# A change to a kernel

A Trainium2 kernel in raw Bass. Each change is traced through the code before it is run; then its result is given, and at the end why.

## The inputs

From the reference program:

~~~python
D_MODEL = 1024
BATCH = 1
SEQ = 1024
DEPTH = 1
DEC_BATCH = 8
DEC_SEQ = 8
PAST_LEN = 8192
PAGE_SIZE = 128
EPS = 1e-6
CONV_W = 4
LRU_WIDTH = D_MODEL
LRU_BLOCKS = 16
LRU_BLOCK = LRU_WIDTH // LRU_BLOCKS
LRU_C = 8.0
GLA_HEADS = 4
GLA_DK = D_MODEL // (2 * GLA_HEADS)
GLA_DV = D_MODEL // GLA_HEADS
GLA_RANK = 16
GLA_TAU = 16.0
GLA_CHUNK = 64
SSD_HEADS = 16
SSD_HEADDIM = D_MODEL // SSD_HEADS
SSD_WIDTH = SSD_HEADS * SSD_HEADDIM
SSD_GROUPS = 2
SSD_STATE = 64
SSD_CHUNK = 64
SSD_CONV_CH = SSD_WIDTH + 2 * SSD_GROUPS * SSD_STATE
MEM_TOKENS = 256
XA_HEADS = 4
XA_HD = D_MODEL // XA_HEADS
D_FF = 256 * (-(-(8 * D_MODEL) // (3 * 256)))
N_BRANCH = 3
IN_SIZES = (LRU_WIDTH, LRU_WIDTH,
            GLA_HEADS * GLA_DK, GLA_HEADS * GLA_DK, GLA_HEADS * GLA_DV, GLA_HEADS * GLA_DV, GLA_RANK,
            SSD_WIDTH, SSD_CONV_CH, SSD_HEADS,
            N_BRANCH * D_MODEL)
N_IN = sum(IN_SIZES)
kernel_name = 'hybrid_lru_gla_ssd_decoder_step'
~~~

The reference program's inputs, by name, type and shape:

~~~text
x_prompt: float32 [1, 1024, 1024]
x_sample: float32 [8, 8, 1024]
mem_prompt: float32 [1, 256, 1024]
state_lru_h: float32 [1, 8, 1024]
state_lru_conv: float32 [1, 8, 3, 1024]
state_gla_S: float32 [1, 8, 4, 128, 256]
state_ssd_h: float32 [1, 8, 16, 64, 64]
state_ssd_conv: float32 [1, 8, 3, 1280]
cache_mem_k: float32 [1, 8, 256, 4, 256]
cache_mem_v: float32 [1, 8, 256, 4, 256]
norm_mix: float32 [1, 1024]
w_in: float32 [1, 1024, 10528]
lru_conv_w: float32 [1, 4, 1024]
lru_conv_b: float32 [1, 1024]
lru_wa: float32 [1, 16, 64, 64]
lru_ba: float32 [1, 1024]
lru_wx: float32 [1, 16, 64, 64]
lru_bx: float32 [1, 1024]
lru_lambda: float32 [1, 1024]
w_lru_out: float32 [1, 1024, 1024]
gla_w_alpha: float32 [1, 16, 512]
gla_b_alpha: float32 [1, 512]
gla_norm: float32 [1, 256]
w_gla_out: float32 [1, 1024, 1024]
ssd_conv_w: float32 [1, 4, 1280]
ssd_conv_b: float32 [1, 1280]
ssd_dt_bias: float32 [1, 16]
ssd_a_log: float32 [1, 16]
ssd_d: float32 [1, 16]
ssd_norm: float32 [1, 1024]
w_ssd_out: float32 [1, 1024, 1024]
w_mix_out: float32 [1, 1024, 1024]
norm_xattn: float32 [1, 1024]
norm_mem: float32 [1, 1024]
w_xq: float32 [1, 1024, 1024]
w_xk: float32 [1, 1024, 1024]
w_xv: float32 [1, 1024, 1024]
w_xo: float32 [1, 1024, 1024]
norm_ffn: float32 [1, 1024]
w_ffn_gate: float32 [1, 1024, 2816]
w_ffn_up: float32 [1, 1024, 2816]
w_ffn_down: float32 [1, 2816, 1024]
norm_final: float32 [1024]
~~~

## The kernel

This version passes the check below. Parts that the changes do not touch are left out, as marked.

~~~python
from contextlib import ExitStack
import concourse.bass as bass
from concourse import mybir
F32 = mybir.dt.float32
F32R = mybir.dt.float32r
ALU = mybir.AluOpType
ACT = mybir.ActivationFunctionType
AX_X = mybir.AxisListType.X
P = 128
D = 1024
DT = D // P
LP = 1024
# ... lines 13 to 15 left out
T = LP + TS
TT = LP // P
GROUPS = [(0, 384), (384, 384), (768, 320)]
# ... lines 19 to 22 left out
SH, HD, NS = 16, 64, 64
# ... lines 24 to 31 left out
SLOTS = 3
GELU_C = 0.7978845608028654
C_LX, C_LG, C_Q, C_K, C_V, C_R, C_LOW = 0, 1024, 2048, 2560, 3072, 4096, 5120
C_Z, C_XBC, C_DT, C_GATE = 5136, 6160, 7440, 7456
R_CONV, R_H0, R_CW, R_CB, R_BA, R_BX, R_LAM = 0, 24, 32, 36, 37, 38, 39
R_NMIX, R_NX, R_NFFN, R_NFIN, R_NMEM, R_NSSD, R_GLA, NROW = 40, 41, 42, 43, 44, 45, 46, 47
Q_CONV, Q_CW, Q_CB, QROW = 0, 24, 28, 29
def plan():
    w, jobs = [], ["pk0", "pk1"]
    def banks(name, n=len(GROUPS)):
        jobs.extend(f"{name}:{g}" for g in range(n))
    def use(tiles, *names, n=len(GROUPS)):
        for name in names:
            banks(name, n)
        if len(tiles) == 2 and len(w) % SLOTS == SLOTS - 1:
            tiles = tiles[::-1]
        w.extend((*tile, f"{names[-1]}:{n - 1}") for tile in tiles)
    for c in range(TT + 1):
        banks(f"xt{c}", 2)
    def out_jobs(b, name):
        for t in range(DT):
            if b < 2 or t:
                use([("in", C_GATE + b * D + t * P)], f"og{b}_{t}")
            use([(name, t * P)], f"ob{b}_{t}")
    for t in range(DT):
        use([("in", C_LX + t * P)], f"lx{t}")
        use([("in", C_LG + t * P)], f"lg{t}")
        if t == 0:
# ... lines 60 to 67 stand in the diff
        banks(f"ga{h}")
        use([("in", C_Q + h * P)], f"gq{h}")
        use([("in", C_K + h * P)], f"gk{h}")
        for v in range(2):
            use([("in", C_R + h * DV + v * P)], f"gr{h}_{v}")
        use([("in", C_V + h * DV), ("in", C_V + h * DV + P)], f"gv{h}", n=5)
        banks(f"gt{h}")
        for c in range(TT + 1):
            banks(f"go{h}_{c}")
    out_jobs(1, "gla_out")
    jobs.append("dtt")
    for t in range(CT):
        use([("in", C_XBC + t * P)], f"sx{t}")
        if t:
            banks(f"st{t - 1}")
    for t in range(DT):
        use([("in", C_Z + t * P)], f"sz{t}")
        banks(f"zt{t - 1}" if t else "qt")
    banks(f"zt{DT - 1}")
    banks("ss0", 2)
    banks("ss1", 2)
    for q in range(2 * TT):
        banks(f"sy{q}")
# ... lines 91 to 100 left out
    use([("in", C_GATE + 2 * D)], "og2_0")
    out_jobs(2, "ssd_out")
    for t in range(DT):
        use([("mix", t * P)], f"mx{t}")
        if t in (4, 5):
            banks(f"mt{t - 4}", 2)
    for t in range(DT):
        use([("xk", t * P)], f"mk{t}", n=1)
# ... lines 109 to 112 left out
    for t in range(DT):
        use([("xv", t * P)], f"mv{t}", n=1)
# ... lines 115 to 119 left out
    for t in range(DT):
        use([("xq", t * P)], f"xq{t}")
# ... lines 122 to 129 left out
    for t in range(DT):
        use([("xo", t * P)], f"xo{t}")
    banks("fn")
    for c in range(FC + 1):
        for i in range(2 if c < FC else 0):
            use([("fg", (2 * c + i) * P)], f"fg{c}_{i}")
            use([("fu", (2 * c + i) * P)], f"fu{c}_{i}")
        for i in range(2 if c else 0):
            use([("fd", (c - 1, i))], *(f"fd{c - 1}_{t}" for t in range(4 * i, 4 * i + 4)))
# ... lines 139 to 141 left out
WLIST, JOBS = plan()
RING = 6
JOB = {name: n for n, name in enumerate(JOBS)}
STEP = {name: n + 1 for n, name in enumerate(("eps", "sc", "nb", "dt_raw", "dt_done", "h_zero", "dab", "cz"))}
STEP |= {name: n + 1 for n, name in enumerate(("lam_exp", "dt_exp", "yi", "mem_std"))}
FIRST_W = {}
for _n, _tile in enumerate(WLIST):
    FIRST_W.setdefault(_tile[:2], _n)
def build(nc, ins, outs):
    I, O = ins, outs
    ctx = ExitStack()
    with ctx:
# ... lines 154 to 158 left out
        arena = sb("arena", [P, (4 * DT * T) + SLOTS * DT * P + 8])
        def at(name, shape, dt, offset):
            return nc.alloc_sbuf_tensor_at(name, shape, dt, offset=base + offset)
        HALF = 4 * DT * T
        Hh = at("Hh", [P, DT, T], F32R, 0)
        Hl = at("Hl", [P, DT, T], F32R, HALF)
# ... lines 165 to 175 left out
        Wh = sb("Wh", [P, SLOTS, DT, P], F32R)
        Wr = at("Wr", [P, SLOTS, DT, P], F32, 4 * HALF)
        Wl = at("Wl", [P, SLOTS, DT, P], F32R, 4 * HALF)
# ... lines 179 to 199 left out
        def wk(i, n=WT, off=0):
            return WK[:, i * WT + off:i * WT + off + n]
# ... lines 202 to 258 left out
        merged = nc.dram_tensor("merged", (3, DT, P, T), F32, kind="Internal").ap()
        dt_scr = nc.dram_tensor("dt_scr", (SH, T), F32, kind="Internal").ap()
        x_scr = nc.dram_tensor("x_scr", ((TT + 1) * P, D), F32, kind="Internal").ap()
        z_scr = nc.dram_tensor("z_scr", ((TT + 1) * P, D), F32, kind="Internal").ap()
        ps_ready = [sem(f"ps_ready{i}") for i in range(RING)]
        ps_free = [sem(f"ps_free{i}") for i in range(RING)]
        w_loaded = [sem(f"w_loaded{i}") for i in range(SLOTS)]
# ... lines 266 to 276 left out
        NW = len(WLIST)
        def ready(eng, name):
            n = JOB[name]
            eng.wait_ge(ps_ready[n % RING], n // RING + 1)
        def read(eng, name):
            n = JOB[name]
            eng.wait_ge(ps_free[n % RING], n // RING + 1)
# ... lines 284 to 287 left out
        def branch_done(eng, b):
            if b == 0:
                eng.wait_ge(S("y_lo"), DT)
            elif b == 1:
# ... lines 292 to 298 left out
        def bank(name):
            return PS[:, JOB[name] % RING]
        def done(ins, name):
            ins.then_inc(ps_ready[JOB[name] % RING], 1)
        def freed(ins, name):
            ins.then_inc(ps_free[JOB[name] % RING], 1)
        n_stores = [0]
        sems = {}
        def S(name):
            if name not in sems:
                sems[name] = sem(name)
            return sems[name]
        def seqs(ap):
            return ap[:, LP:T].rearrange("p (b l) -> p b l", b=NB)
        def bc(ap, n):
            return ap.unsqueeze(2).broadcast_to([ap.shape[0], ap.shape[1], n])
        def mid(ap, n):
            return ap.unsqueeze(1).broadcast_to([ap.shape[0], n, ap.shape[1]])
        block = ctx.enter_context(nc.Block())
        @block.sync
        def _(sp):
            src = {"in": "w_in", "lru_out": "w_lru_out", "gla_out": "w_gla_out", "ssd_out": "w_ssd_out",
                   "mix": "w_mix_out", "xk": "w_xk", "xv": "w_xv", "xq": "w_xq", "xo": "w_xo",
                   "fg": "w_ffn_gate", "fu": "w_ffn_up"}
            for n, (kind, col, _) in enumerate(WLIST):
                if n >= SLOTS:
                    ready(sp, WLIST[n - SLOTS][2])
                if kind == "fd":
                    c, half = col
# ... lines 328 to 333 stand in the diff
        @block.gpsimd
        def _(pool):
            chain = [0]
            def link(ins):
                chain[0] += 1
                ins.then_inc(masks, 1)
                pool.wait_ge(masks, chain[0])
            def select(tile, compare, pattern, base, cm, fill=0.0):
                link(pool.affine_select(out=tile, in_=tile, pattern=pattern, compare_op=compare, fill=fill,
                                        base=base, channel_multiplier=cm))
            GE = ALU.is_ge
            link(pool.memset(ident[:], 0.0))
            select(ident[:], ALU.not_equal, [[-1, P]], 0, 1, 1.0)
            for tile in (ones, m_le, m_gt, m_ch, s_le, s_gt, seqcol, seqm):
                link(pool.memset(tile[:], 1.0))
            link(pool.memset(rmask, 1.0))
            select(m_le[:], GE, [[1, P]], 0, -1)
            select(m_gt[:], GE, [[-1, P]], -1, 1)
            select(m_ch[:], GE, [[1, P]], 0, -1)
            ch = m_ch[:].rearrange("p (a c) -> p a c", a=2)
            select(ch, GE, [[-GCH, 2], [0, GCH]], 0, 1)
            sl = s_le[:].rearrange("p (b c) -> p b c", b=NB)
            select(sl, GE, [[LS, NB], [1, LS]], 0, -1)
            select(sl, GE, [[-LS, NB], [0, LS]], 0, 1)
            sg = s_gt[:].rearrange("p (b c) -> p b c", b=NB)
            select(sg, GE, [[-LS, NB], [-1, LS]], -1, 1)
            select(sg, GE, [[LS, NB], [0, LS]], LS - 1, -1)
            select(seqcol[:], GE, [[-LS, NB]], 0, 1)
            select(seqcol[:], GE, [[LS, NB]], LS - 1, -1)
            select(seqm[:], GE, [[-LS, NB], [1, TS]], 0, 0)
            select(seqm[:], GE, [[LS, NB], [-1, TS]], LS - 1, 0)
            link(pool.memset(rmask[:, 0:LP].rearrange("p (a c) -> p a c", c=GCH)[:, :, 0:1], 0.0))
            link(pool.memset(seqs(rmask)[:, :, 0:1], 0.0))
            assert chain[0] == NMASK, chain[0]
            splits = [0]
# ... lines 369 to 374 stand in the diff
                    pool.tensor_tensor(Wl[:, n % SLOTS], Wr[:, n % SLOTS], Wh[:, n % SLOTS].bitcast(F32),
                                       ALU.subtract).then_inc(w_split, 1)
                splits[0] = max(splits[0], end)
            split_to(FIRST_W["in", C_Z + 7 * P] + 1 + SLOTS)
            def weight_x(q, part=None):
                c, g = divmod(q, 2)
                n = P if c < TT else TS
                dt = DTK[0:n, 0, c, :]
                x = pairs(wk(3)[0:n, g * 512:(g + 1) * 512])
                def per_head(ap):
                    ap = ap[0:n, 8 * g:8 * g + 8].rearrange("p (k a) -> p k a", a=2)
                    return ap.unsqueeze(3).broadcast_to([n, 4, 2, HD])
                if part != "skip":
                    pool.wait_ge(S(f"xs_in{g}"), 16 * (c + 1))
                    pool.wait_ge(S("wj"), c + 1)
                if part != "skip" and c < TT:
                    if q >= 2:
                        ready(pool, f"sy{q - 2}:0")
                    pool.tensor_tensor(XW(q).rearrange("p k (a d) -> p k a d", a=2), x, per_head(WJ(c)), ALU.mult)
                elif part != "skip":
                    dst = pairs(wk(5)[0:TS, g * 512:(g + 1) * 512])
                    pool.tensor_tensor(dst, x, per_head(WJ(c)), ALU.mult).then_inc(S("wx2"), 1)
                if part != "state":
# ... lines 398 to 415 left out
        def _(pe):
            def project_group(name, w, g, Rh, Rl, last=True):
                t0, n = GROUPS[g]
                free_bank(pe, f"{name}:{g}")
                for k in range(DT):
                    for i, (L, R) in enumerate(((Wh, Rh), (Wh, Rl), (Wl, Rh))):
                        mm = pe.matmul(bank(f"{name}:{g}")[:, 0:n], L[:, w % SLOTS, k, :], R[:, k, t0:t0 + n],
# ... lines 423 to 426 left out
            def project(name, w, Rh, Rl):
                pe.wait_ge(w_split, w + 1)
                for g in range(len(GROUPS)):
                    project_group(name, w, g, Rh, Rl)
            def project_by_tile(names, w, by_tile):
                pe.wait_ge(w_split, w + 2)
                for name in names:
                    for g in range(len(GROUPS)):
                        free_bank(pe, f"{name}:{g}")
                for k in range(DT):
                    pe.wait_ge(S(by_tile[0]), by_tile[1] + k + 1)
                    for j, name in enumerate(names):
                        for i, (L, R) in enumerate(((Wh, Hh), (Wh, Hl), (Wl, Hh))):
                            for g, (t0, n) in enumerate(GROUPS):
                                mm = pe.matmul(bank(f"{name}:{g}")[:, 0:n], L[:, (w + j) % SLOTS, k, :],
# ... lines 442 to 445 left out
            def project_tokens(name, w, Ah=Hh, Al=Hl):
                pe.wait_ge(w_split, w + 2)
                slots = slice(w % SLOTS, w % SLOTS + 2) if w % SLOTS < SLOTS - 1 else slice(0, SLOTS, SLOTS - 1)
                for c in range(TT + 1):
# ... lines 450 to 452 left out
                    for k in range(DT):
                        for i, (A, W) in enumerate(((Ah, Wh), (Al, Wh), (Ah, Wl))):
# ... lines 455 to 470 left out
            def fp32_all(name, lhsT, rhs):
                for g, (t0, n) in enumerate(GROUPS):
# ... lines 473 to 475 left out
            def out_jobs(b, kind):
                for t in range(DT):
                    if b < 2 or t:
                        project(f"og{b}_{t}", FIRST_W["in", C_GATE + b * D + t * P], Hh, Hl)
                    if t == 0:
                        branch_done(pe, b)
                    project(f"ob{b}_{t}", FIRST_W[kind, t * P], Yh, Yl)
# ... lines 483 to 488 left out
                mm = turn(bank("pk1")[:, k * QROW:(k + 1) * QROW], WK[0:QROW, WT + k * P:WT + (k + 1) * P], QROW)
            done(mm, "pk1")
            for c in range(TT + 1):
                n = P if c < TT else TS
                pe.wait_ge(S("x_scaled"), c + 1)
                for k in range(DT):
                    if k % 4 == 0:
                        free_bank(pe, f"xt{c}:{k // 4}")
                    mm = turn(bank(f"xt{c}:{k // 4}")[:, (k % 4) * P:(k % 4) * P + n],
                              wk(5 + c % 2)[0:n, k * P:(k + 1) * P], n)
                    if k % 4 == 3:
                        done(mm, f"xt{c}:{k // 4}")
            pe.wait_ge(w_split, 2)
            for g in range(len(GROUPS)):
                pe.wait_ge(S("h_lo"), min(3 * g + 3, TT + 1))
                for w, name in enumerate(("lx0", "lg0")):
                    project_group(name, w, g, Hh, Hl)
            for t in range(DT):
                if t:
                    project(f"lx{t}", FIRST_W["in", C_LX + t * P], Hh, Hl)
                    project(f"lg{t}", FIRST_W["in", C_LG + t * P], Hh, Hl)
                if t == 0:
                    pe.wait_ge(S("wax"), 64)
# ... lines 512 to 519 stand in the diff
                    free_bank(pe, f"lt:{k // 4}")
                mm = turn(bank(f"lt:{k // 4}")[0:36, (k % 4) * P:(k % 4 + 1) * P], CB[:, k, :], P)
                if k % 4 == 3:
                    done(mm, f"lt:{k // 4}")
            out_jobs(0, "lru_out")
            V = WK[:, 6 * WT:8 * WT].rearrange("p (c v) -> p c v", c=TT + 1)
            KEt = wk(1).rearrange("p (c d) -> p c d", c=TT + 1)
            QT, KT = wk(0)[:, 0:T], wk(4)[:, 0:T]
            def log_gates(h):
                read(pe, "low:2")
                pe.wait_ge(S(f"wal{h % 2}"), 16 * (h // 2 + 1))
                fp32_all(f"ga{h}", CB[0:16].rearrange("p k c -> p (k c)")[:, h % 2 * P:h % 2 * P + P], wk(3)[0:16])
            log_gates(0)
            for h in range(GH):
                A = [YA[:, i] for i in (2 * h, 2 * h + 1, DT + 2 * h, DT + 2 * h + 1)]
                project(f"gq{h}", FIRST_W["in", C_Q + h * P], Hh, Hl)
                project(f"gk{h}", FIRST_W["in", C_K + h * P], Hh, Hl)
                for v in range(2):
                    project(f"gr{h}_{v}", FIRST_W["in", C_R + h * DV + v * P], Hh, Hl)
                wv = min(FIRST_W["in", C_V + h * DV], FIRST_W["in", C_V + h * DV + P])
                project_tokens(f"gv{h}", wv)
                pe.wait_ge(S("ke"), h + 1)
                turn_tile(f"gt{h}", A[0])
                att = lambda c: A[1][:, c % 2 * P:c % 2 * P + P]
# ... lines 544 to 599 left out
                        pe.matmul(bank(f"{name}:0")[0:n, 0:DV], att(c)[0:n, 0:n], V[0:n, c, :], start=True, stop=False,
                                  skip_group_check=True)
                        pe.wait_ge(S("kem"), h + 1)
                        for b in range(NB):
                            e = h * 24 + 16 + b
                            pe.wait_ge(S("s_upd"), e - 1)
                            mm = pe.matmul(PM[:, 0, 0:256] if b % 2 == 0 else bank(f"{name}:2")[:, 0:256], KEm[:, b, :],
                                           V[0:TS, c, :], start=True, stop=True)
                            if b < NB - 1:
                                mm.then_inc(S("ds"), 1)
                            else:
                                done(mm, f"{name}:2")
                            gla_state_in(pe, h, b)
                            mm = pe.matmul(bank(f"{name}:0")[0:n, 0:DV], QZ[:, b, :], Sb(b), start=False,
                                           stop=(b == NB - 1), skip_group_check=True)
                            if b < NB - 1:
                                mm.then_inc(S("sb_int"), 1)
                    done(mm, f"{name}:0")
                    if c:
                        turn_o(c - 1)
                if h + 1 < GH:
                    log_gates(h + 1)
                turn_o(TT)
# ... lines 623 to 629 stand in the diff
                mm = turn(bank("dtt")[0:n, c * SH:(c + 1) * SH], wk(6)[0:SH, c * P:c * P + n], SH)
            done(mm, "dtt")
            for t in range(CT):
                project(f"sx{t}", FIRST_W["in", C_XBC + t * P], Hh, Hl)
                if t:
                    pe.wait_ge(S("s_act"), t)
                    turn_tile(f"st{t - 1}", wk(4) if t - 1 < DT else bT)
            for t in range(DT + 1):
                if t < DT:
                    project(f"sz{t}", FIRST_W["in", C_Z + t * P], Hh, Hl)
                if t:
                    read(pe, f"sz{t - 1}:2")
                    turn_tile(f"zt{t - 1}", wk(3 + (t - 1) % 2))
                else:
                    pe.wait_ge(S("sconv"), CT)
                    for k in range(CT):
                        if k % 4 == 0:
                            free_bank(pe, f"qt:{k // 4}")
                        mm = turn(bank(f"qt:{k // 4}")[0:27, (k % 4) * P:(k % 4 + 1) * P], CQ[:, k, :], P)
                        if k % 4 == 3 or k == CT - 1:
                            done(mm, f"qt:{k // 4}")
            def sums(c):
                n = P if c < TT else TS
# ... lines 653 to 774 left out
            project("og2_0", FIRST_W["in", C_GATE + 2 * D], Hh, Hl)
# ... lines 776 to 778 left out
            def sum_up(i, name):
                for g, (t0, n) in enumerate(GROUPS):
# ... lines 781 to 793 left out
            def project_memory(name, w):
# ... lines 795 to 797 left out
                for k in range(DT):
                    for i, (L, R) in enumerate(((Wh, MNh), (Wh, MNl), (Wl, MNh))):
                        mm = pe.matmul(bank(name)[:, 0:M], L[:, w % SLOTS, k, :], R[:, k, :],
# ... lines 801 to 809 left out
            for t in range(DT):
                name, w = f"mx{t}", FIRST_W["mix", t * P]
                pe.wait_ge(w_split, w + 1)
                if t == 0:
                    for g in range(3):
                        free_bank(pe, f"mx0:{g}")
                    for k in range(DT):
                        pe.wait_ge(S("mi_lo"), k + 1)
                        for i, (L, R) in enumerate(((Wh, Hh), (Wh, Hl), (Wl, Hh))):
                            for g, (t0, n) in enumerate(GROUPS):
                                pe.matmul(bank(f"mx0:{g}")[:, 0:n], L[:, w % SLOTS, k, :], R[:, k, t0:t0 + n],
                                          start=(k == 0 and i == 0), stop=False, skip_group_check=True)
                for g in range(3):
                    if t:
                        project_group(name, w, g, Hh, Hl, last=False)
# ... lines 825 to 834 left out
            for t in range(DT):
                project_memory(f"mk{t}", FIRST_W["xk", t * P])
# ... lines 837 to 840 left out
            for t in range(DT):
                if t == 4:
                    read(pe, "vt0:1")
                project_memory(f"mv{t}", FIRST_W["xv", t * P])
# ... lines 845 to 849 left out
            project_by_tile(("xq0", "xq1"), FIRST_W["xq", 0], ("nrm_lo", 0))
            for t in range(2, DT):
                project(f"xq{t}", FIRST_W["xq", t * P], Hh, Hl)
# ... lines 853 to 949 left out
            for t in range(DT):
                project(f"xo{t}", FIRST_W["xo", t * P], Hh, Hl)
            sum_up(1, "fn")
            for c in range(FC + 1):
                if c < FC:
                    if c == 0:
                        project_by_tile(("fg0_0", "fu0_0"), FIRST_W["fg", 0], ("nrm_lo", DT))
                    for i in range(1 if c == 0 else 0, 2):
                        for kind in ("fg", "fu"):
                            project(f"{kind}{c}_{i}", FIRST_W[kind, (2 * c + i) * P], Hh, Hl)
                if c:
                    e = c - 1
                    pe.wait_ge(S("f_lo"), 2 * c)
                    for t in range(DT):
                        name = f"fd{e}_{t}"
                        w = FIRST_W["fd", (e, t // 4)]
                        pe.wait_ge(w_split, w + 1)
                        for g, (t0, n) in enumerate(GROUPS):
                            free_bank(pe, f"{name}:{g}")
                            for k in range(2):
                                for i, (L, R) in enumerate(((Wh, Fh), (Wh, Fl), (Wl, Fh))):
                                    lhsT = L[:, w % SLOTS].rearrange("p (k a) m -> p k (a m)", k=2)[:, k, t % 4 * P:(t % 4 + 1) * P]
# ... lines 972 to 991 left out
        def _(act):
# ... lines 993 to 999 left out
            def all_groups(name, dst, func, bias=0.0, scale=1.0):
                for g, (t0, n) in enumerate(GROUPS):
# ... lines 1002 to 1004 left out
                for g in range(len(GROUPS)):
# ... lines 1006 to 1009 left out
            def out_jobs(b):
# ... lines 1011 to 1038 left out
                for k in range(DT):
# ... lines 1040 to 1043 left out
                    act.activation(Hh[:, k], MI(k), ACT.Copy).then_inc(S("mi_hi"), 1)
# ... lines 1045 to 1048 left out
            for row, name, n in ((R_CW, "lru_conv_w", CW), (R_CB, "lru_conv_b", 1), (R_BA, "lru_ba", 1),
# ... lines 1050 to 1052 left out
                src = I[name][0] if n > 1 else I[name]
                act.dma_start(wk(0)[row:row + n, 0:D], src).then_inc(packs, 16)
            act.dma_start(wk(0)[R_NFIN:R_NFIN + 1, 0:D], I["norm_final"].unsqueeze(0)).then_inc(packs, 16)
            act.dma_start(wk(0)[R_CONV:R_CONV + NB * HIST, 0:D],
                          I["state_lru_conv"][0].rearrange("b k f -> (b k) f")).then_inc(packs, 16)
            act.dma_start(wk(0)[R_H0:R_H0 + NB, 0:D], I["state_lru_h"][0]).then_inc(packs, 16)
            act.dma_start(wk(0)[R_GLA:R_GLA + 1, 0:GH * DK], I["gla_b_alpha"]).then_inc(packs, 16)
            act.dma_start(wk(0)[R_GLA:R_GLA + 1, GH * DK:GH * DK + DV], I["gla_norm"]).then_inc(packs, 16)
            pq = WK[:, WT:WT + SCC]
            act.dma_start(pq[Q_CONV:Q_CONV + NB * HIST],
                          I["state_ssd_conv"][0].rearrange("b k f -> (b k) f")).then_inc(packs, 16)
            act.dma_start(pq[Q_CW:Q_CW + CW], I["ssd_conv_w"][0]).then_inc(packs, 16)
            act.dma_start(pq[Q_CB:Q_CB + 1], I["ssd_conv_b"]).then_inc(packs, 16)
            for i, name in enumerate(("lru_wa", "lru_wx")):
                blocks = I[name][0].rearrange("(t two) i j -> two i t j", two=2)
# ... lines 1068 to 1070 left out
            def load_x(c):
# ... lines 1072 to 1074 left out
                x = I["x_prompt"][0, c * P:c * P + n] if c < TT else I["x_sample"].rearrange("b l f -> (b l) f")
# ... lines 1076 to 1078 left out
            def split_x(c):
# ... lines 1080 to 1082 left out
                act.activation(Hh[:, :, c * P:c * P + n],
                               wk(7)[:, 0:DT * n].rearrange("p (k t) -> p k t", k=DT), ACT.Copy).then_inc(S("h_hi"), 1)
# ... lines 1085 to 1110 left out
            for t in range(DT):
# ... lines 1112 to 1116 left out
                for g, (t0, n) in enumerate(GROUPS):
                    np_ = min(n, LP - t0)
                    ready(act, f"{name}:{g}")
                    ins = act.activation(xin_p[:, HIST + t0:HIST + t0 + np_], bank(f"{name}:{g}")[:, 0:np_], ACT.Copy)
                    if g < 2:
                        freed(ins, f"{name}:{g}")
                ins = act.activation(xin_s[:, :, HIST:], bank(f"{name}:2")[:, LP - 768:T - 768]
                                     .rearrange("p (b l) -> p b l", b=NB), ACT.Copy)
                freed(ins, f"{name}:2")
                if t:
                    act.wait_ge(S("y_lo"), t)
                all_groups(f"lg{t}", wk(5), ACT.Copy)
                act.activation(wk(6)[:, 0:T], wk(5)[:, 0:T], ACT.Square).then_inc(S("g_sq"), 1)
                if t == 0:
                    act.wait_ge(S("dve_step"), STEP["sc"])
                all_groups(f"lr{t}", wk(2), ACT.Tanh, bias=SC[:, t, 1:2], scale=0.5)
                link(act.activation(wk(3)[:, 0:T], wk(2)[:, 0:T], ACT.Tanh, bias=SC[:, t, 0:1], scale=SC[:, t, 0:1]))
                act.activation(wk(2)[:, 0:T], wk(2)[:, 0:T], ACT.Exp, bias=NSC[:, t:t + 1],
                               scale=NSC[:, t:t + 1]).then_inc(S("a"), 1)
                all_groups(f"li{t}", wk(4), ACT.Tanh, bias=SC[:, t, 2:3], scale=0.5)
                act.wait_ge(S("g_inner"), t + 1)
                act.activation(wk(6)[:, 0:T], wk(6)[:, 0:T], ACT.Tanh, scale=GELU_C).then_inc(S("g_tanh"), 1)
                act.wait_ge(S("u_var"), t + 1)
                act.activation(wk(3)[:, 0:T], wk(3)[:, 0:T], ACT.Sqrt, scale=0.25).then_inc(S("u_mult"), 1)
# ... lines 1141 to 1153 stand in the diff
            for a in range(2):
                read(act, f"lt:{a}")
            store(O["p_lru_conv"][0, 0], wk(2)[0:3, 0:D])
            store(O["s_lru_conv"][0].rearrange("b k f -> (b k) f"), wk(2)[3:27, 0:D])
            store(O["p_lru_h"][0:1, 0, :], wk(2)[27:28, 0:D])
            store(O["s_lru_h"][0], wk(2)[28:36, 0:D])
            def load_alpha(h):
                if h >= 2:
                    ready(act, f"ga{h - 2}:2")
                act.dma_start(CB[0:16].rearrange("p k c -> p (k c)")[:, h % 2 * P:h % 2 * P + P],
                              I["gla_w_alpha"][0, :, h * P:(h + 1) * P]).then_inc(S(f"wal{h % 2}"), 16)
            load_alpha(0)
            load_alpha(1)
            out_jobs(0)
            for t in range(DT - 2, DT):
                sum_stored(act, 0, t)
            act.wait_ge(S("m_new"), DT)
            V = WK[:, 6 * WT:8 * WT].rearrange("p (c v) -> p c v", c=TT + 1)
            KEt = wk(1).rearrange("p (c d) -> p c d", c=TT + 1)
            RS = [wk(2)[:, 0:T], wk(5)[:, 0:T]]
            act.wait_ge(S("dt_put"), 16)
            for h in range(GH):
                A = [YA[:, i] for i in (2 * h, 2 * h + 1, DT + 2 * h, DT + 2 * h + 1)]
                on = lambda c: A[1][:, 256 + c % 2 * DV:256 + (c % 2 + 1) * DV]
# ... lines 1178 to 1182 left out
                for g, (t0, n) in enumerate(GROUPS):
# ... lines 1184 to 1199 left out
                for v in range(2):
                    for g, (t0, n) in enumerate(GROUPS):
# ... lines 1202 to 1205 left out
                for b in range(3):
                    act.dma_start(Sb(b), I["state_gla_S"][0, b, h]).then_inc(S(f"sb_in{b}"), 16)
                for a in range(5):
                    name = f"gv{h}:{a}"
                    ready(act, name)
                    if a < 4:
                        ins = act.activation(V[:, 2 * a:2 * a + 2].rearrange("p c v -> p (c v)"), bank(name), ACT.Copy)
                    else:
                        ins = act.activation(V[0:TS, 8], bank(name)[0:TS, 0:DV], ACT.Copy)
                    freed(ins, name)
                for a in range(3):
                    name = f"gt{h}:{a}"
                    ready(act, name)
                    if a < 2:
                        ins = act.activation(KEt[:, 4 * a:4 * a + 4].rearrange("p c d -> p (c d)"), bank(name), ACT.Copy)
                    else:
                        ins = act.activation(KEt[0:TS, 8], bank(name)[0:TS, 0:P], ACT.Copy)
# ... lines 1223 to 1225 left out
                for c in range(TT + 1):
# ... lines 1227 to 1229 left out
                    if c == TT:
                        act.wait_ge(S("s_upd"), h * 24 + 16)
                        act.dma_start(O["p_gla_S"][0, 0, h], St(0)).then_inc(S("gs_put"), 16)
                        for b in range(NB):
                            act.wait_ge(S("s_upd"), h * 24 + 17 + b)
                            act.dma_start(O["s_gla_S"][0, b, h], So(b)).then_inc(S(f"sb_put{b % 2}"), 16)
                            if b + 3 < NB:
                                act.wait_ge(S("sb_int"), h * 7 + b + 1)
                                act.dma_start(Sb(b), I["state_gla_S"][0, b + 3, h]).then_inc(S(f"sb_in{b % 3}"), 16)
# ... lines 1239 to 1248 left out
                for v in range(2):
                    act.activation(Yh[:, 2 * h + v], RS[v], ACT.Copy).then_inc(S("gy_hi"), 1)
            branch_done(act, 1)
            act.dma_start(wk(6)[0:SH, 0:T], dt_scr).then_inc(S("dt_in"), 16)
            act.dma_start(DTB, I["ssd_dt_bias"].broadcast_to([P, SH])).then_inc(S("dt_in"), 16)
            act.dma_start(ALOG, I["ssd_a_log"].broadcast_to([P, SH])).then_inc(S("dt_in"), 16)
            act.dma_start(DBC, I["ssd_d"].broadcast_to([P, SH])).then_inc(S("dt_in"), 16)
# ... lines 1256 to 1270 left out
            def copy_turned(name, dst, scale=1.0):
                for a in range(3):
                    ready(act, f"{name}:{a}")
                    if a < 2:
                        ins = act.activation(dst[:, 4 * a:4 * a + 4].rearrange("p c n -> p (c n)"), bank(f"{name}:{a}"),
                                             ACT.Copy, scale=scale)
                    else:
                        ins = act.activation(dst[0:TS, 8], bank(f"{name}:2")[0:TS, 0:P], ACT.Copy, scale=scale)
# ... lines 1279 to 1294 left out
            for t in range(CT):
# ... lines 1296 to 1298 left out
                for g, (t0, n) in enumerate(GROUPS):
                    np_ = min(n, LP - t0)
                    ready(act, f"{name}:{g}")
                    ins = act.activation(xin_p[:, HIST + t0:HIST + t0 + np_], bank(f"{name}:{g}")[:, 0:np_], ACT.Copy)
                    if g < 2:
                        freed(ins, f"{name}:{g}")
                freed(act.activation(xin_s[:, :, HIST:], bank(f"{name}:2")[:, LP - 768:T - 768]
                                     .rearrange("p (b l) -> p b l", b=NB), ACT.Copy), f"{name}:2")
# ... lines 1307 to 1318 left out
            for t in range(DT):
# ... lines 1320 to 1322 left out
                for g, (t0, n) in enumerate(GROUPS):
# ... lines 1324 to 1331 left out
                freed(act.activation(tails[0][:, 0:512], bank("qt:0")[0:27], ACT.Copy), "qt:0")
                ready(act, "qt:1")
                act.activation(tails[0][:, 512:768], bank("qt:1")[0:27, 0:256], ACT.Copy)
                freed(act.activation(tails[1][:, 0:256], bank("qt:1")[0:27, 256:512], ACT.Copy), "qt:1")
                ready(act, "qt:2")
                freed(act.activation(tails[1][:, 256:512], bank("qt:2")[0:27, 0:256], ACT.Copy), "qt:2")
# ... lines 1338 to 1357 left out
            def state_in(b):
                src = I["state_ssd_h"][0, b].rearrange("(g k h) p n -> g (h p) k n", g=2, k=4)
# ... lines 1360 to 1388 left out
            def hi_y(q):
# ... lines 1390 to 1392 left out
                for k in range(4):
                    ins = act.activation(Yh[:, 4 * g + k, c * P:c * P + n], PM[:, 1, k * P:k * P + n], ACT.Copy,
# ... lines 1395 to 1418 left out
            freed(act.activation(wk(2, 512), bank("po"), ACT.Copy), "po")
# ... lines 1420 to 1423 left out
            def copy_state(b):
# ... lines 1425 to 1431 left out
                freed(act.activation(wk(1, 512, b % 2 * 512), bank(name), ACT.Copy), name)
            act.wait_ge(stored, 16 * n_stores[0])
            act.wait_ge(S("dve_step"), STEP["cz"])
            for b in range(NB + 1):
                if b < NB:
                    copy_state(b)
                if b:
# ... lines 1439 to 1442 left out
                    freed(act.activation(SO[(b - 1) % 2], bank(name), ACT.Copy), name)
# ... lines 1444 to 1446 left out
            act.activation(YI[0][0:TS], PM[0:TS, 0, :], ACT.Copy)
            act.activation(YI[1][0:TS], PM[0:TS, 1, :], ACT.Copy).then_inc(S("act_step"), 1)
# ... lines 1449 to 1459 left out
            def load_xt(t):
                cols = slice(t * P, (t + 1) * P)
                act.dma_start(XT[:, t % 2, 0:TT], I["x_prompt"][0, :, cols].rearrange("(c p) f -> p c f", p=P))\
                    .then_inc(S(f"xt_in{t % 2}"), 16)
                act.dma_start(XT[0:TS, t % 2, TT], I["x_sample"].rearrange("b l f -> (b l) f")[:, cols])\
# ... lines 1465 to 1468 left out
            act.dma_start(MV, I["mem_prompt"][0].rearrange("(m p) f -> p m f", p=P)).then_inc(S("mem_in"), 16)
            def square(i, k):
# ... lines 1471 to 1475 left out
                for t0, n in GROUPS:
                    act.activation(wk(4 + k % 2)[:, t0:t0 + n], X[:, k, t0:t0 + n], ACT.Square).then_inc(S("nrm_sq"), 1)
            def roots(name):
                for g, (t0, n) in enumerate(GROUPS):
# ... lines 1480 to 1482 left out
            def mem_hi(i):
                read(act, f"mt{i}:0")
                read(act, f"mt{i}:1")
                act.activation(MNh[:, :, i * P:(i + 1) * P], wk(7, D).rearrange("p (k m) -> p k m", k=DT), ACT.Copy)\
                    .then_inc(S("mem_hi"), 1)
            for t in range(DT):
                all_groups(f"mx{t}", X[:, t], ACT.Copy)
# ... lines 1490 to 1500 left out
            def hi_weights(n):
                act.wait_ge(w_loaded[n % SLOTS], 16 * (n // SLOTS + 1))
                act.wait_ge(w_hi, n)
                act.activation(Wh[:, n % SLOTS], Wr[:, n % SLOTS], ACT.Copy).then_inc(w_hi, 1)
            def copy_turned_kv(name, dst):
                for m in range(2):
                    ready(act, f"{name}:{m}")
                    freed(act.activation(dst[:, m], bank(f"{name}:{m}"), ACT.Copy), f"{name}:{m}")
            w0 = FIRST_W["xk", 0]
            for t in range(SLOTS):
                hi_weights(w0 + t)
            for t in range(2 * DT):
# ... lines 1513 to 1518 left out
                freed(act.activation(dst, bank(name)[:, 0:M], ACT.Copy), name)
                if t + SLOTS < 2 * DT:
                    hi_weights(w0 + t + SLOTS)
# ... lines 1522 to 1539 left out
            for t in range(DT):
                all_groups(f"xq{t}", Q[:, t], ACT.Copy)
# ... lines 1542 to 1554 left out
            def turned_probs(c):
# ... lines 1556 to 1559 left out
                for a in range(2):
                    ready(act, f"{name}:{a}")
                    freed(act.activation(PrT(c)[:, 4 * a:4 * a + 4, 0:n],
                                         bank(f"{name}:{a}").rearrange("p (k t) -> p k t", k=4)[:, :, 0:n], ACT.Copy),
                          f"{name}:{a}")
            def outputs(c):
                n = P if c < TT else TS
                name = f"xv{c}" if c < TT else "xw"
                for a in range(2):
                    ready(act, f"{name}:{a}")
                    act.activation(Hh[:, 4 * a:4 * a + 4, c * P:c * P + n],
                                   bank(f"{name}:{a}").rearrange("p (k t) -> p k t", k=4)[:, :, 0:n], ACT.Copy)\
                        .then_inc(S("xo_hi"), 1)
            def load_kv(b, which):
                act.dma_start(KVb[b % 2], I[f"cache_mem_{which}"][0, b].rearrange("(m p) h d -> p m (h d)", p=P))\
# ... lines 1575 to 1583 left out
            for s in range(4 * NB):
# ... lines 1585 to 1587 left out
                act.activation(KTb[:, s % 4 * 2:s % 4 * 2 + 2].rearrange("p k m -> p (k m)"), PM[:, s % 2, :], ACT.Copy)\
# ... lines 1589 to 1598 left out
            for a in range(2):
                ready(act, f"{name}:{a}")
                freed(act.activation(wk(6)[0:TS, 512 * a:512 * a + 512], bank(f"{name}:{a}")[0:TS], ACT.Copy), f"{name}:{a}")
# ... lines 1602 to 1607 left out
            for k in range(DT):
                act.wait_ge(S("nrm_t"), k + 1)
                act.activation(Hh[:, k], wk(4 + k % 2)[:, 0:T], ACT.Copy).then_inc(S("nrm_hi"), 1)
            for c in range(FC):
                for i in range(2):
# ... lines 1613 to 1616 left out
                    for g, (t0, n) in enumerate(GROUPS):
# ... lines 1618 to 1624 left out
                    act.activation(Fh[:, c % 2, i], wk(q % 4)[:, 0:T], ACT.Copy).then_inc(S("f_hi"), 1)
# ... lines 1626 to 1634 left out
            for c in range(TT + 1):
# ... lines 1636 to 1639 left out
                for a in range(2):
                    ready(act, f"{name}:{a}")
                    freed(act.activation(wk(c % 2)[0:n, 512 * a:512 * a + 512], bank(f"{name}:{a}")[0:n], ACT.Copy,
# ... lines 1643 to 1651 left out
        def _(dve):
# ... lines 1653 to 1660 left out
            def lo_sum(k):
                dve.wait_ge(S("mi_hi"), k + 1)
                dve.tensor_tensor(Hl[:, k], MI(k), Hh[:, k].bitcast(F32), SUB).then_inc(S("mi_lo"), 1)
            def out_jobs(b):
                for t in range(DT):
# ... lines 1666 to 1669 left out
                    for g, (t0, n) in enumerate(GROUPS):
# ... lines 1671 to 1703 left out
            def lo_x(c):
                n = P if c < TT else TS
                dve.wait_ge(S("h_hi"), c + 1)
                dve.tensor_tensor(Hl[:, :, c * P:c * P + n], wk(7)[:, 0:DT * n].rearrange("p (k t) -> p k t", k=DT),
                                  Hh[:, :, c * P:c * P + n].bitcast(F32), SUB).then_inc(S("h_lo"), 1)
# ... lines 1709 to 1751 left out
            for t in range(DT):
# ... lines 1753 to 1780 left out
                ins = dve.tensor_tensor(Yl[:, t], G, Yh[:, t].bitcast(F32), SUB)
# ... lines 1782 to 1791 left out
            for h in range(GH):
# ... lines 1793 to 1804 left out
                for src, dst, size in ((A[1][:, 0:LP], A[0][:, 0:LP], GCH), (A[1][:, LP:T], A[0][:, LP:T], LS)):
                    s3 = chunks(src, size)
                    ins = dve.tensor_tensor(chunks(dst, size), s3[:, :, size - 1:size]
# ... lines 1808 to 1812 left out
                for g, (t0, n) in enumerate(GROUPS):
# ... lines 1814 to 1819 left out
                for g, (t0, n) in enumerate(GROUPS):
# ... lines 1821 to 1829 left out
                for v in range(2):
                    for g, (t0, n) in enumerate(GROUPS):
# ... lines 1832 to 1867 left out
                    else:
                        for b in range(NB):
                            gla_state_in(dve, h, b)
                            if h * NB + b >= 2:
                                dve.wait_ge(S(f"sb_put{b % 2}"), 16 * (h * 4 + b // 2))
                            if b < NB - 1:
                                dve.wait_ge(S("ds"), h * 15 + TT + b + 1)
                            else:
                                ready(dve, f"{name}:2")
                            update(24 * h + 16 + b, PM[:, 0, 0:256] if b % 2 == 0 else bank(f"{name}:2")[:, 0:256], b)
                    dve.wait_ge(S("g_std"), q + 1)
                    st = ST[0:n, 24 + q % 2:25 + q % 2]
                    ins = dve.reciprocal(st, st)
                    freed(ins, f"{name}:2")
                    read(dve, f"{name}:2")
                    freed(dve.tensor_scalar(on(c)[0:n], bank(f"{name}:0")[0:n, 0:DV], st, None, MUL), f"{name}:0")
                    if c:
                        gate_o(c - 1)
                gate_o(TT)
                for v in range(2):
                    dve.wait_ge(S("gy_hi"), 2 * h + v + 1)
                    ins = dve.tensor_tensor(Yl[:, 2 * h + v], RS[v], Yh[:, 2 * h + v].bitcast(F32), SUB)
                ins.then_inc(S("gy_lo"), 1)
# ... lines 1891 to 1897 stand in the diff
            freed(dve.tensor_tensor(DTK[0:TS, 0, TT, :], turned[0:TS, TT, :], DTB[0:TS], ADD), "dtt")
            read(dve, "dtt")
            dve.memset(DTK[:, 1], 0.0).then_inc(S("dve_step"), 1)
            dve.wait_ge(S("dve_step"), STEP["dt_raw"])
            dve.wait_ge(S("act_step"), STEP["dt_exp"])
            tl = [wk(7, 144, 288 + 144 * i) for i in range(5)]
            atanh_of(tl[0], tl[2], tl[3], tl[4])
            dt = DTK[:, 0].rearrange("p c h -> p (c h)")
            link(stt(dt, tl[2], 2.0, tl[1], MUL, ADD))
            link(dve.tensor_scalar(tl[2], dt, -1.0, None, MUL))
            dve.tensor_tensor(DTK[:, 1], tl[2].rearrange("p (c h) -> p c h", c=TT + 1), mid(ALOG, TT + 1), MUL)\
                .then_inc(S("dve_step"), 1)
            dve.wait_ge(S("dve_step"), STEP["dt_done"])
            xin = wk(3)
            xin_p = xin[:, 0:HIST + LP]
            xin_s = xin[:, HIST + LP:HIST + LP + NB * (HIST + LS)].rearrange("p (b c) -> p b c", b=NB)
            b_tok = wk(2).rearrange("p (c n) -> p c n", c=TT + 1)
            b_tok = wk(2).rearrange("p (c n) -> p c n", c=TT + 1)
            link(dve.memset(xin_p[:, 0:HIST], 0.0))
            for t in range(CT):
                for g in range(3):
                    read(dve, f"sx{t}:{g}")
                if 1 <= t <= DT:
# ... lines 1921 to 1931 left out
            for t in range(DT):
                zt = wk(3 + t % 2)
                for g, (t0, n) in enumerate(GROUPS):
# ... lines 1935 to 1942 left out
            def tile_sums(c):
# ... lines 1944 to 1947 left out
                for g in range(2):
                    ins = dve.tensor_tensor(CBM[0:n, g * P:g * P + n], PM[0:n, 0, 160 + g * P:160 + g * P + n], le[:], MUL)
# ... lines 1950 to 1967 left out
            def outputs(q):
# ... lines 1969 to 1991 left out
                ins = dve.tensor_tensor(y, y, wk(3)[0:n, g * 512:(g + 1) * 512], ADD)
# ... lines 1993 to 2067 left out
            def add_square(i, k):
# ... lines 2069 to 2074 left out
                for g, (t0, n) in enumerate(GROUPS):
# ... lines 2076 to 2078 left out
            def inverses(name):
                for g, (t0, n) in enumerate(GROUPS):
# ... lines 2081 to 2107 left out
            for k in range(DT):
# ... lines 2109 to 2112 left out
                link(dve.tensor_copy(Hh[:, k], dst))
                dve.tensor_tensor(Hl[:, k], dst, Hh[:, k].bitcast(F32), SUB).then_inc(S("nrm_lo"), 1)
# ... lines 2115 to 2133 left out
            def outputs(c):
                n = P if c < TT else TS
                name = f"xv{c}" if c < TT else "xw"
                for a in range(2):
                    cols = slice(c * P, c * P + n)
                    dve.wait_ge(S("xo_hi"), 2 * c + a + 1)
                    freed(dve.tensor_tensor(Hl[:, 4 * a:4 * a + 4, cols],
                                            bank(f"{name}:{a}").rearrange("p (k t) -> p k t", k=4)[:, :, 0:n],
                                            Hh[:, 4 * a:4 * a + 4, cols].bitcast(F32), SUB), f"{name}:{a}")
# ... lines 2143 to 2165 left out
            def add_to_x(name, t):
                for g, (t0, n) in enumerate(GROUPS):
# ... lines 2168 to 2176 left out
            for k in range(DT + 1):
# ... lines 2178 to 2182 left out
                if k:
                    dve.wait_ge(S("nrm_hi"), k)
                    dve.tensor_tensor(Hl[:, k - 1], wk(4 + (k - 1) % 2)[:, 0:T], Hh[:, k - 1].bitcast(F32), SUB)\
# ... lines 2186 to 2189 left out
            for c in range(FC + 1):
                for i in range(2 if c < FC else 0):
                    q = 2 * c + i
                    h = wk(q % 4)[:, 0:T]
                    for g, (t0, n) in enumerate(GROUPS):
# ... lines 2195 to 2197 left out
                    for g, (t0, n) in enumerate(GROUPS):
# ... lines 2199 to 2223 left out
_INS = ["x_prompt", "x_sample", "mem_prompt", "state_lru_h", "state_lru_conv", "state_gla_S", "state_ssd_h",
        "state_ssd_conv", "cache_mem_k", "cache_mem_v", "norm_mix", "w_in", "lru_conv_w", "lru_conv_b", "lru_wa",
# ... lines 2226 to 2229 left out
def kernel(**inputs):
# ... lines 2231 to 2235 left out
    ins = {name: nc.dram_tensor(f"in_{name}", arrays[f"in_{name}"].shape, F32, kind="ExternalInput").ap()
           for name in _INS}
    outs = {name: nc.dram_tensor(f"out_{name}", shape, F32, kind="ExternalOutput").ap() for name, shape in _OUTS}
# ... lines 2239 to 2241 left out
~~~

## The check

Each version is built for the chip and then run in the instruction-level simulator with its race detector on. The run must end, and the outputs must be finite and agree with the reference within bounds. A version can fail by a data race, a semaphore race, a deadlock, NaN or inf, wrong values, a read of memory that it has not written, or a refusal by the build. The simulator fills memory that was never written with NaN and refuses most reads of bytes that still belong to an earlier tile.

## Change 1, to the kernel above

~~~diff
--- before.py
+++ after.py
@@ -60,8 +60,7 @@
             jobs[-6:] = [f"{name}:{g}" for g in range(3) for name in ("lx0", "lg0")]
         banks(f"lr{t}")
         banks(f"li{t}")
-    use([("in", C_LOW)], "low")
-    use([("in", C_DT)], "dt")
+    use([("lowdt", C_LOW)], "low")
     banks("lt", 2)
     out_jobs(0, "lru_out")
     for h in range(GH):
@@ -328,6 +327,11 @@
                     tile = I["w_ffn_down"][0, 2 * c * P:(2 * c + 2) * P, half * 512:half * 512 + 512]
                     dst = Wr[:, n % SLOTS].rearrange("p (k a) m -> p k (a m)", k=2)
                     sp.dma_start(dst, tile.rearrange("(k p) m -> p k m", p=P)).then_inc(w_loaded[n % SLOTS], 16)
+                elif kind == "lowdt":
+                    for i, start in enumerate((C_LOW, C_DT)):
+                        tile = I["w_in"][0, :, start:start + 64]
+                        ins = sp.dma_start(Wr[:, n % SLOTS, :, 64 * i:64 * i + 64], tile.rearrange("(k p) m -> p k m", p=P))
+                        ins.then_inc(w_loaded[n % SLOTS] if i else S("dt_in"), 16)
                 else:
                     tile = I[src[kind]][0, :, col:col + P]
                     sp.dma_start(Wr[:, n % SLOTS], tile.rearrange("(k p) m -> p k m", p=P)).then_inc(w_loaded[n % SLOTS], 16)
@@ -369,6 +373,8 @@
             def split_to(end):
                 for n in range(splits[0], min(end, NW)):
                     pool.wait_ge(w_loaded[n % SLOTS], 16 * (n // SLOTS + 1))
+                    if WLIST[n][0] == "lowdt":
+                        pool.wait_ge(S("dt_in"), 16)
                     if WLIST[n][0] not in ("xk", "xv"):
                         pool.tensor_copy(Wh[:, n % SLOTS], Wr[:, n % SLOTS]).then_inc(w_hi, 1)
                     pool.wait_ge(w_hi, n + 1)
@@ -512,8 +518,7 @@
                 pe.wait_ge(S("conv"), t + 1)
                 fp32_all(f"lr{t}", YA[:, DT + t, 0:P], wk(1))
                 fp32_all(f"li{t}", YA[:, DT + t, P:2 * P], wk(1))
-            project("low", FIRST_W["in", C_LOW], Hh, Hl)
-            project("dt", FIRST_W["in", C_DT], Hh, Hl)
+            project("low", FIRST_W["lowdt", C_LOW], Hh, Hl)
             pe.wait_ge(S("cb"), DT)
             for k in range(DT):
                 if k % 4 == 0:
@@ -623,7 +628,7 @@
             out_jobs(1, "gla_out")
             bT, cT = wk(0), wk(1)
             b_tok = wk(2).rearrange("p (c n) -> p c n", c=TT + 1)
-            pe.wait_ge(S("dt_in"), 64)
+            pe.wait_ge(S("dt_in"), 80)
             free_bank(pe, "dtt")
             for c in range(TT + 1):
                 n = P if c < TT else TS
@@ -1141,13 +1146,13 @@
                 act.wait_ge(S("y"), t + 1)
                 act.activation(Yh[:, t], wk(5)[:, 0:T], ACT.Copy).then_inc(S("y_hi"), 1)
             branch_done(act, 0)
-            for name, i in (("low", 3), ("dt", 7)):
-                for g, (t0, n) in enumerate(GROUPS):
-                    ready(act, f"{name}:{g}")
-                    freed(act.activation(wk(i)[0:16, t0:t0 + n], bank(f"{name}:{g}")[0:16, 0:n], ACT.Copy), f"{name}:{g}")
+            for g, (t0, n) in enumerate(GROUPS):
+                ready(act, f"low:{g}")
+                act.activation(wk(3)[0:16, t0:t0 + n], bank(f"low:{g}")[0:16, 0:n], ACT.Copy)
+                freed(act.activation(wk(7)[64:80, t0:t0 + n], bank(f"low:{g}")[64:80, 0:n], ACT.Copy), f"low:{g}")
             for g in range(3):
-                read(act, f"dt:{g}")
-            act.dma_start(dt_scr, wk(7)[0:16, 0:T]).then_inc(S("dt_put"), 16)
+                read(act, f"low:{g}")
+            act.dma_start(dt_scr, wk(7)[64:80, 0:T]).then_inc(S("dt_put"), 16)
             for a in range(2):
                 ready(act, f"lt:{a}")
                 freed(act.activation(wk(2)[0:36, 512 * a:512 * a + 512], bank(f"lt:{a}")[0:36], ACT.Copy), f"lt:{a}")
@@ -1891,7 +1896,7 @@
                 dve.wait_ge(S("gy_lo"), h + 1)
             out_jobs(1)
             link(dve.memset(DTK, 0.0))
-            dve.wait_ge(S("dt_in"), 64)
+            dve.wait_ge(S("dt_in"), 80)
             ready(dve, "dtt")
             turned = bank("dtt")[:, 0:144].rearrange("p (c h) -> p c h", c=TT + 1)
             dve.tensor_tensor(DTK[:, 0, 0:TT, :], turned[:, 0:TT, :], mid(DTB, TT), ADD)
~~~

### Trace

1. The hunks, in order.
- `plan()`: tiles `("in", C_LOW)` and `("in", C_DT)` become one tile `("lowdt", C_LOW)` with jobs `low:0..2`. Jobs `dt:0..2` go.
- SP: a `lowdt` branch with two DMAs into `Wr[:, n % 3, :, 0:64]` and `[..., 64:128]`, the first incrementing `dt_in`, the second `w_loaded`.
- Pool: `split_to` adds a wait for `dt_in` at 16.
- PE: one projection instead of two, and the later `dt_in` wait goes from 64 to 80.
- ACT: PSUM rows 0:16 go to `wk(3)[0:16]`, rows 64:80 to `wk(7)[64:80]`, and `dt_scr` is stored from the latter.
- DVE: the `dt_in` wait goes from 64 to 80.

2. Plan numbers. The LRU loop adds 16 tiles (n = 0..15), so the new tile is n = 16, slot 16 % 3 = 1. Formerly n = 16 and 17 were used, and every later tile now moves down by one. `FIRST_W` is keyed by `_tile[:2]`, and the PE looks up `FIRST_W["lowdt", C_LOW]`, which exists. `src[kind]` has no `lowdt` entry, but the `elif` is taken before that lookup.

3. Does the slot shift break the paired tiles? After 17 tiles come 16 from `out_jobs(0, ...)` and 4 for head 0, so the V pair starts at n = 37, slot 1; formerly it was 38, slot 2. The swap condition `len(w) % SLOTS == SLOTS - 1` is now false, so the tiles stay in order in slots 1 and 2. `project_tokens` has w % 3 = 1 < 2 and takes `slice(1, 3)`: first tile, then second. Each head adds 6 tiles, so heads 1, 2 and 3 start at 43, 49 and 55, all slot 1. `wv` is a min over both keys. The other pair users take `(w + j) % SLOTS`. The shift is harmless there.

4. Bank shift. Three jobs fewer moves every later job by 3 modulo `RING` = 6. `bank`, `done`, `freed`, `ready` and `read` all compute from `JOB[name]`, in both index and threshold n // 6 + 1. Around the edit the order is lr7 (3), li7 (3), low (3), lt (2), og0_0. The bank of `low:0` was last used by `lr7:0`, `lt:0` by `li7:0`, and `og0_0:0` by `li7:2`. All are drained by ACT inside its t loop, before it reaches the low copies. The PE order low, lt and the ACT order low, lt agree. No cycle forms. `PM` is addressed apart from the named jobs; its definition is left out.

5. SP writes. At n = 16, `ready(sp, WLIST[13][2])` runs before either DMA. Tile 13 is the previous occupant of slot 1, so its matmuls have ended before both halves of `Wr` are overwritten; `Wl` shares those bytes and is covered by the same wait. Each destination is [128, 8, 64], the source `I["w_in"][0, :, start:start + 64]` rearranged to [128, 8, 64]. Columns reach 5184 and 7504, below `N_IN` = 7456 + 3072 = 10528. Together the halves write all 128 columns, so no byte stays unwritten.

6. Could Pool split before both halves land? The DMAs may finish in either order. The first half's completion is only on `dt_in`, the second's only on `w_loaded[1]`. Slot 1 has loads 1, 4, 7, 10, 13, 16, and each adds exactly 16; the wait is 16 * (5 + 1) = 96. Pool then waits `dt_in` >= 16. The Trainium skill's DMA page says that only the full 16 means all data landed, and each in-flight DMA here has its own semaphore. Both halves are landed before `tensor_copy`.

7. Can `dt_in` reach 16 by another increment? The ACT increments are the loads of `wk(6)`, `DTB`, `ALOG` and `DBC`, issued after `branch_done(act, 1)`. Before that, ACT passes `ready(act, "low:0")`, which needs the PE projection of tile 16, which needs `w_split` >= 17, which Pool increments after its wait on `dt_in`. Thus no ACT increment can precede or meet Pool's wait. Total: 16 + 4 * 16 = 80. The PE and DVE waits at 80 need all five DMAs, so a partial sum cannot satisfy them. Another `dt_in` wait might lie in left-out lines 1256 to 1270; those lines are not printed. The printed DVE step waits 80 before it posts `dt_raw`, so a consumer behind `dt_raw` is covered.

8. PE. `project` waits `w_split` >= 17 and writes 128 output rows in each group of 384, 384 and 320 columns, each at most one bank. Stationary column 0..15 gives low, and column 64 + j gives the dt head j. Rows 16:64 and 80:128 hold finite projections of neighbouring weights, which nobody reads.

9. ACT copies. For each g the first copy, from rows 0:16, carries no increment; the second carries `freed`. Might a bank be rewritten, or `wk(3)` read, before the first copy ends? The skill's PSUM page calls the ScalarE queue strict FIFO. That alone speaks of queue order; the stronger support is that the `sx` and `lx` drains on this engine do the same: the `xin_p` copy of g = 2 has no increment, and the `xin_s` copy after it releases the bank, with consumers reading both. An increment attached to the later same-engine instruction therefore covers the earlier one under this check. `log_gates` waits `read(pe, "low:2")`, the last second copy, and then reads `wk(3)[0:16]`, all columns covered: 384 + 384 + 320 = 1088 = T.

10. Operand legality. PSUM `[64:80]` and SBUF `[64:80]` both start at partition 64, a quadrant boundary, on the same partitions, with 16 channels in fp32. Lanes do not have to cross partitions.

11. Store of dt. ACT waits `read(act, "low:g")` for g = 0..2 and then issues the DMA from `wk(7)[64:80, 0:T]` to `dt_scr`, 16 rows into (16, T). It reads what step 9 wrote. The reload into `wk(6)[0:SH]` follows `act.wait_ge(S("dt_put"), 16)`, and so do the V copies over `wk(7)`. Might rows 64:80 of `wk(7)` still be in use by someone when rows 0:16 were not? The drain comes after `branch_done(act, 0)`, which waits `y_lo` = 8, the end of the LRU branch; the full-height work tiles of that branch are finished by then. Printed lines show no separate tenant of rows 64:80.

12. Removed waits. The waits on `dt:g` went with jobs that no longer exist. ACT's `read` on `low:g` replaces them and covers both copies. No printed line names `dt:` any more.

13. Weighing. No printed step leads to a fault. The riskiest new access is Pool's read of the first half in `Wr[:, 1, :, 0:64]`, closed by `pool.wait_ge(S("dt_in"), 16)` together with the ordering in step 7. The residual risk is an unseen wait on `dt_in` or an unseen tenant of `wk(7)`. The forecast is a pass.

Verdict before the run: it passes the check (chance of passing: 84 in 100).

### Result

The version passed the check. It also gave the right result on a Trainium2 chip.

## Why change 1 passed

A near version read memory that it had not written, or went out of bounds:

~~~text
RuntimeError: Attempt to read data for sbuf tensor Wr_62 (id: 21) accessed memory that's potentially conflicting with
  - Wl_63 (line 160, 
~~~

From that version to this one:

~~~diff
--- before.py
+++ after.py
@@ -330,6 +330,6 @@
                 elif kind == "lowdt":
                     for i, start in enumerate((C_LOW, C_DT)):
-                        tile = I["w_in"][0, :, start:start + 32]
-                        ins = sp.dma_start(Wr[:, n % SLOTS, :, 32 * i:32 * i + 32], tile.rearrange("(k p) m -> p k m", p=P))
+                        tile = I["w_in"][0, :, start:start + 64]
+                        ins = sp.dma_start(Wr[:, n % SLOTS, :, 64 * i:64 * i + 64], tile.rearrange("(k p) m -> p k m", p=P))
                         ins.then_inc(w_loaded[n % SLOTS] if i else S("dt_in"), 16)
                 else:
@@ -1150,8 +1150,8 @@
                 ready(act, f"low:{g}")
                 act.activation(wk(3)[0:16, t0:t0 + n], bank(f"low:{g}")[0:16, 0:n], ACT.Copy)
-                freed(act.activation(wk(7)[32:48, t0:t0 + n], bank(f"low:{g}")[32:48, 0:n], ACT.Copy), f"low:{g}")
+                freed(act.activation(wk(7)[64:80, t0:t0 + n], bank(f"low:{g}")[64:80, 0:n], ACT.Copy), f"low:{g}")
             for g in range(3):
                 read(act, f"low:{g}")
-            act.dma_start(dt_scr, wk(7)[32:48, 0:T]).then_inc(S("dt_put"), 16)
+            act.dma_start(dt_scr, wk(7)[64:80, 0:T]).then_inc(S("dt_put"), 16)
             for a in range(2):
                 ready(act, f"lt:{a}")
~~~

The risky place is Pool's read of the whole slot: `pool.tensor_copy(Wh[:, n % SLOTS], Wr[:, n % SLOTS])` takes all 128 columns of each of the 8 k blocks. `Wr` and `Wl` both start at `4 * HALF`, so anything the loads leave out still belongs to the `Wl` tile of the slot's previous occupant, n = 13.

The line that keeps it right is `Wr[:, n % SLOTS, :, 64 * i:64 * i + 64]`. For i = 0 and 1 it writes columns 0:64 and 64:128, all 128. The near version wrote `32 * i:32 * i + 32`, columns 0:32 and 32:64, leaving 64 columns per block as `Wl` bytes. Its message names a read of `Wr_62` conflicting with `Wl_63`. The reading instruction is not named; it is likely that `tensor_copy`.

The rule comes from the message and the check: most reads of bytes that still belong to another tensor are refused. The extra columns feed output rows that nobody uses, but they are read all the same.

Arrival is guarded too: `pool.wait_ge(w_loaded[n % SLOTS], 16 * (n // SLOTS + 1))` waits for 96, and `pool.wait_ge(S("dt_in"), 16)` covers the first half. ACT's four increments of `dt_in` come only after the projection that needs this split, so they cannot satisfy that wait; with them the total is 16 + 4 * 16 = 80.

The trace in hindsight. The forecast was right. Step 5 decided it: "Together the halves write all 128 columns, so no byte stays unwritten", and it also noted that `Wl` shares those bytes. Steps 6 and 7 closed the arrival and the count of 80. The last step ranked the arrival of the first half as riskiest, while the near run failed on coverage, which step 5 had closed. The recount agrees: tile 16 in slot 1, V pairs at 37, 43, 49 and 55, threshold 96. Steps 7 and 11 left open an unseen `dt_in` wait and an unseen user of `wk(7)` rows 64:80; the passing run shows no fault from either.

To carry over. When one whole-tile load is replaced by several partial DMAs into a buffer that aliases another tensor, add up the written columns against what the next whole-tile read takes, including columns whose results are discarded.
